# A change to a kernel

A Trainium2 kernel in raw Bass. Each change is traced through the code before it is run; then its result is given, and at the end why.

## The inputs

From the reference program:

~~~python
D_MODEL = 1024
BATCH = 1
SEQ = 256
DEPTH = 2
GRID_W = 64
CTX_LEN = 256
NORM_EPS = 1e-6
A_HEADS = 4
A_DK = 128
A_DV = 128
A_CONV = 5
A_CHUNK = 64
B_HEADS = 8
B_Q_RANK = 384
B_KV_RANK = 256
B_NOPE = 64
B_ROPE = 32
B_DV = 64
B_QBLOCK = 128
ROPE_THETA = 10000.0
C_HEADS = 16
C_DH = D_MODEL // C_HEADS
WIN_R = 8
WIN_C = 16
D_FF = 2816
N_EXPERTS = 8
TOP_K = 2
D_FF_EXPERT = 3584
N_EVEN = (DEPTH + 1) // 2
N_ODD = DEPTH // 2
IN_SPLITS = (A_HEADS * A_DK, A_HEADS * A_DK, A_HEADS * A_DV, A_HEADS * A_DV, 2 * A_HEADS, 2 * A_HEADS, B_Q_RANK, B_KV_RANK, B_ROPE)
IN_DIM = sum(IN_SPLITS)
MIX_OUT = A_HEADS * A_DV + B_HEADS * B_DV
kernel_name = 'hybrid_gdn_mla_nat_moe_dit'
F32 = jnp.float32
_drawn_inputs = setup_inputs
def setup_inputs(seed: int = 0) -> dict:
    key = jax.random.key(seed)
    ks = iter(list(jax.random.split(key, 40)))
    D = D_MODEL
    nrm = lambda shape, scale: jax.random.normal(next(ks), shape, F32) * scale
    gain = lambda shape: 1.0 + 0.02 * jax.random.normal(next(ks), shape, F32)
    dt = jnp.exp(jax.random.uniform(next(ks), (N_EVEN, 2, A_HEADS), F32, math.log(1e-3), math.log(1e-1)))
    return {
        'x': nrm((BATCH, SEQ, D), 1.0),
        'c': nrm((BATCH, D), 1.0),
        'ctx': nrm((BATCH, CTX_LEN, D), 1.0),
        'c_ctx': nrm((D,), 1.0),
        'ada_w': nrm((DEPTH, D, 6 * D), 0.5 * D ** -0.5),
        'ada_b': nrm((DEPTH, 6 * D), 0.01),
        'norm_g': gain((DEPTH, 2, D)),
        'ev_w_in': nrm((N_EVEN, D, IN_DIM), D ** -0.5),
        'ev_conv_w': nrm((N_EVEN, A_CONV, 2 * A_HEADS * A_DK + A_HEADS * A_DV), A_CONV ** -0.5),
        'ev_a_log': jnp.log(jax.random.uniform(next(ks), (N_EVEN, 2, A_HEADS), F32, 1.0, 16.0)),
        'ev_dt_bias': dt + jnp.log(-jnp.expm1(-dt)),
        'ev_gdn_norm_g': gain((N_EVEN, A_DV)),
        'ev_q_norm_g': gain((N_EVEN, B_Q_RANK)),
        'ev_w_uq': nrm((N_EVEN, B_Q_RANK, B_HEADS * (B_NOPE + B_ROPE)), B_Q_RANK ** -0.5),
        'ev_kv_norm_g': gain((N_EVEN, B_KV_RANK)),
        'ev_w_ukv': nrm((N_EVEN, B_KV_RANK, B_HEADS * (B_NOPE + B_DV)), B_KV_RANK ** -0.5),
        'ev_w_out': nrm((N_EVEN, MIX_OUT, D), MIX_OUT ** -0.5),
        'ev_ffn_wg': nrm((N_EVEN, D, D_FF), D ** -0.5),
        'ev_ffn_wu': nrm((N_EVEN, D, D_FF), D ** -0.5),
        'ev_ffn_wd': nrm((N_EVEN, D_FF, D), D_FF ** -0.5),
        'od_w_qkv': nrm((N_ODD, D, 3 * D), D ** -0.5),
        'od_rpb': nrm((N_ODD, C_HEADS, 2 * WIN_R - 1, 2 * WIN_C - 1), 0.1),
        'od_w_out': nrm((N_ODD, D, D), D ** -0.5),
        'od_router': nrm((N_ODD, D, N_EXPERTS), D ** -0.5),
        'od_exp_wg': nrm((N_ODD, N_EXPERTS, D, D_FF_EXPERT), D ** -0.5),
        'od_exp_wu': nrm((N_ODD, N_EXPERTS, D, D_FF_EXPERT), D ** -0.5),
        'od_exp_wd': nrm((N_ODD, N_EXPERTS, D_FF_EXPERT, D), D_FF_EXPERT ** -0.5),
        'final_norm_g': gain((D,)),
    }
def setup_inputs(seed=0):
    import zlib
    import numpy as np
    out = dict(_drawn_inputs(seed))
    spreads = {}
    factors = {'ev_a_log': 2.788,
     'ev_gdn_norm_g': 38.884,
     'ev_q_norm_g': 8.0,
     'ev_kv_norm_g': 8.0,
     'od_rpb': 45.304,
     'final_norm_g': 10.055}
    for name, (base, spread) in spreads.items():
        noise = np.random.default_rng([zlib.crc32(name.encode()), seed]).standard_normal(out[name].shape)
        drawn = base * np.exp(spread * noise) if base else spread * noise
        out[name] = __import__('jax').numpy.asarray(drawn.astype(out[name].dtype))
    for name, factor in factors.items():
        out[name] = (out[name] * factor).astype(out[name].dtype)
    return out
~~~

## The kernel

This version passes the check below. Parts that the changes do not touch are left out, as marked.

~~~python
import math
from contextlib import ExitStack
import concourse.bass as bass
import numpy as np
from concourse import mybir
P = 128
D = 1024
KB = D // P
L = 256
NT = 2 * L // P
T = 2 * L
EPS = 1e-6
# ... lines 13 to 22 left out
E, FFE = 8, 3584
# ... lines 24 to 31 left out
GROUP = 448
RING_E, SLOT_E = 8, 8 * GROUP
# ... lines 34 to 72 left out
def build(nc, A, out):
# ... lines 74 to 76 left out
    with ctx:
# ... lines 78 to 91 left out
        ZS = sb("ZS", [P, NT, 512], parts=[(0, NT * 512)])
        YB = sb("YB", [P, 4, T], parts=[(0, 4 * T)])
        XT = sb("XT", [P, 3840], parts=[(0, 3840)])
        CM = sb("CM", [P, N_CONST, P])
        CS = sb("CS", [P, 384])
        WM = sb("WM", [P, GRID_W])
        MOD = sb("MOD", [P, 3, 512])
# ... lines 99 to 163 left out
        DINV, EINV = ([[cut(4, P) for _ in range(2)] for _ in range(2)] for _ in range(2))
# ... lines 165 to 196 left out
        HET = ZS[:, :, :].rearrange("p a b -> p (a b)")[:, 0:14 * P].rearrange("p (q k t) -> p q k t", q=2, k=7)
        HE = [CM[:, 1:8, :].rearrange("p a b -> p (a b)"), MOD[:, :, :].rearrange("p a b -> p (a b)")[:, 0:2 * GROUP]]
# ... lines 199 to 231 left out
        PS = ctx.enter_context(nc.psum_tensor("PS", [P, 8, 512], f32))
# ... lines 233 to 259 left out
        def chunk(key, shape, source, free, place=None):
            first.setdefault(key, len(stream))
            stream.append((shape, source, free))
            slot_of.append((slot_of[-1] + 2) % RING if place is None else place)
# ... lines 264 to 331 left out
        def unit(key, stage, at, c, view, free, place=None):
            unit_of[key] = len(units)
            w = view(slot(c, stream[c][0] or (KB, 512)))
            high = place if place is not None else WH[stage][at % 2][:, 0:int(np.prod(w.shape[1:]))]
# ... lines 336 to 376 left out
        NGR, NPAIR = FFE // GROUP, FFE // (2 * GROUP)
        NUP, NDN = 2 * NPAIR, 2 * NPAIR
        NEC = 2 * NUP + NDN
        SLOTS_E = RING_E + 2
        PAIRED = E - 1
        ROUNDS = [(0, 1)] + [(w, 2) for w in range(1, PAIRED, 2)] + [(w, 1) for w in range(PAIRED, E)]
        LAST_PAIR = PAIRED - 2
        ORDER = {}
        for nx in (1, 2):
            order = [(s, part, u) for s in range(2) for part in range(2) for u in range(2)]
            for s in range(2, nx * NPAIR + 2):
                order += [(s - 2, "down", i) for i in range(2)]
                if s < nx * NPAIR:
                    order += [(s, part, u) for part in range(2) for u in range(2)]
            ORDER[nx] = order
        def slot_number(w, i):
            if w < PAIRED:
# ... lines 394 to 396 left out
        for w, nx in ROUNDS:
# ... lines 398 to 400 left out
        RAISED = [NEC // RING_E * PAIRED - len(range(i, NEC * PAIRED, SLOTS_E)) for i in range(RING_E)]
        def chunk_at(w, i):
            if isinstance(w, int) and w < PAIRED:
# ... lines 404 to 418 left out
        gu_mm, dn_mm = sem("gate_up_mm"), sem("expert_down_mm")
# ... lines 420 to 467 left out
        e_grp, e_silu, e_h, e_htr, e_htev, e_y, e_sc, e_add, e_zero = (sem(n) for n in (
# ... lines 469 to 477 left out
        def _(sp):
            def everywhere(ap, n):
                return bass.AP(tensor=ap.tensor, offset=0, ap=[[0, P], [1, n]])
            def load_ada_b(l):
                rows = A["ada_b"][l:l + 1, :].rearrange("o (g c n) -> (o c) g n", g=3, c=4)
                for r in range(2):
                    sp.dma_start(BADD[r:r + 97:32, :, :], rows).then_inc(s_bias, 16)
# ... lines 485 to 575 left out
            def used(w, nx, i):
                s, part, _ = ORDER[nx][i]
                if part == "down":
                    sp.wait_ge(dn_mm, 2 * NPAIR * w + 2 * s + 2)
                elif part:
                    sp.wait_ge(e_grp, NGR * w + 2 * s + 2)
                else:
                    sp.wait_ge(gu_mm, NPAIR * w + s + 1)
            def load(at, e, p, part, u):
                if part == "down":
                    sp.dma_start(expert_slot(at), wd[e, p, :, SLOT_E * u:SLOT_E * u + SLOT_E]).then_inc(arrived_e[at], 16)
                else:
                    sp.dma_start(expert_slot(at), (wg, wu)[u][e, part, p, :, :]).then_inc(arrived_e[at], 16)
# ... lines 589 to 595 left out
            for w, nx in ROUNDS:
                for i in range(NEC * nx):
# ... lines 598 to 602 left out
                    if w == PAIRED and i < RING_E:
                        sp.nop().then_inc(arrived_e[at], 16 * RAISED[at])
                    s, part, u = ORDER[nx][i]
                    load(at, w + s % nx, s // nx, part, u)
            sp.wait_ge(rt_tab, 2)
            waves = sp.value_load(RI[0:1, 0:1], min_val=E, max_val=WAVES)
            with sp.If(waves > E):
                with sp.Fori(E, waves) as w:
                    e = sp.value_load(RI[0:1, bass.ds(w - E + 1, 1)], min_val=0, max_val=E - 1)
                    for i in range(NEC):
                        if i < RING_E:
                            s, part, _ = ORDER[1][i - RING_E]
                            assert part == "down" or s == NPAIR - 1
                            sp.wait_ge(*((dn_mm, 2 * NPAIR * (w - 1) + 2 * s + 2) if part == "down" else
                                         (e_grp, NGR * (w - 1) + 2 * s + 2)))
# ... lines 618 to 625 left out
        def _(pool):
# ... lines 627 to 660 left out
            pool.nop().then_inc(done["pool"], 1)
# ... lines 662 to 673 left out
            pool.nop().then_inc(x_ok, 1)
# ... lines 675 to 681 left out
            pool.nop().then_inc(done["pool"], 1)
# ... lines 683 to 719 left out
            pool.nop().then_inc(done["pool"], 1)
# ... lines 721 to 734 left out
            pool.nop().then_inc(done["pool"], 1)
        @block.scalar
        def _(act):
# ... lines 738 to 766 left out
            def x_high(i, nt0, nxt):
                act.wait_ge(norm_ev, nt0 + i + 1)
                tile = slice(i * P, i * P + P)
# ... lines 770 to 794 left out
            act.nop().then_inc(done["act"], 1)
# ... lines 796 to 842 left out
            act.nop().then_inc(done["act"], 1)
# ... lines 844 to 851 left out
            act.nop().then_inc(done["act"], 1)
# ... lines 853 to 865 left out
            act.nop().then_inc(done["act"], 1)
# ... lines 867 to 886 left out
            act.nop().then_inc(done["act"], 1)
            def attention(pairs, base, pm, pt, depth, scale):
# ... lines 889 to 910 left out
                act.nop().then_inc(done["act"], 1)
# ... lines 912 to 917 left out
            def expand(s):
                for d in dirs:
# ... lines 920 to 922 left out
                    for q in D_PARTS[d]:
                        r = slice(32 * q, 32 * q + 32)
# ... lines 925 to 927 left out
            act.nop().then_inc(done["act"], 1)
# ... lines 929 to 934 left out
            def level_ready(l, s):
                for d in dirs:
# ... lines 937 to 939 left out
                    for r in range(0, P, 2 * n):
                        rows, cols = slice(r, r + n), slice(r + n, r + 2 * n)
                        last = act.activation(DIR[d]["Y"][rows, :, cols], of[rows, :, cols], ACT.Copy)
# ... lines 943 to 946 left out
            for s in range(NT):
                level_ready(6, s)
                for d in dirs:
# ... lines 950 to 953 left out
                    for h in range(4):
                        hs = slice(h * DK, h * DK + DK)
# ... lines 956 to 983 left out
            act.nop().then_inc(done["act"], 1)
# ... lines 985 to 989 left out
            for t in range(NT):
                tile = slice(t * P, t * P + P)
# ... lines 992 to 999 left out
            act.nop().then_inc(done["act"], 1)
# ... lines 1001 to 1026 left out
            for _ in ("out0", "norm1"):
                act.nop().then_inc(done["act"], 1)
# ... lines 1029 to 1046 left out
            act.nop().then_inc(done["act"], 1)
# ... lines 1048 to 1058 left out
                               scale=1.0 / D).then_inc(norm_sd, 1)
            def normed_2(i):
                act.wait_ge(norm_rstd, 4 + i // 2)
                if i >= 2:
                    act.wait_ge(norm_tr, 8 + i - 1)
                act.activation(XN2[i % 2], X[:, i, :], ACT.Copy, scale=SS[:, 16 + i:17 + i]).then_inc(xn_ready, 1)
            two_squares_2(0)
            normed_2(0)
            normed_2(1)
            two_squares_2(1)
            x_high(0, 8, "qkv")
            normed_2(2)
            x_high(1, 8, "qkv")
            normed_2(3)
            act.wait_ge(down_mm, NDOWN + 7)
            make_high("qkv", 1)
            x_high(2, 8, "qkv")
            for _ in ("down", "norm2"):
                act.nop().then_inc(done["act"], 1)
            after = {2 * j: [("qkv", j + 2)] for j in range(6)}
            after |= {12: [("qkv4", 0)], 14: [("qkv4", 1), ("qkv5", 0)], 18: [("qkv5", 1)]}
            for i in range(0, 24, 2):
                act.wait_ge(qkv_mm, i + 1)
                to, of = qkv_place(i)
                act.activation(to, of, ACT.Copy).then_inc(qkv_ev[0], 1)
                for key in after.get(i, ()):
                    make_high(*key)
                if i == 0:
                    x_high(3, 8, "qkv")
            act.wait_ge(qkv_ev[0], 12)
            act.nop().then_inc(done["act"], 1)
            begin(act, "act", "natt")
            act.dma_start(FG, everywhere(A["final_norm_g"], D)).then_inc(s_fg, 16)
            attention(N_PAIRS, NM, PC, PCT, 2, DH ** -0.5)
            begin(act, "act", "out1")
            act.activation(SS[:, 20:21], EPSC[:, 0:1], ACT.Sqrt)
            def square(i):
                act.wait_ge(out_ev, 2 * NT + 2 + i + 1)
                seq(act.activation(QB[:, 0:D], X[:, i, :], ACT.Square, accum_out=SS[:, i:i + 1]))
            def token_columns(i, a):
                act.wait_ge(norm_tr, 12 + i + 1)
                act.activation(fT[:, 4 * a:4 * a + 4, i * P:i * P + P],
                               PS[:, 4 + 2 * i + a, :].rearrange("p (k t) -> p k t", k=4), ACT.Copy).then_inc(ft_act, 1)
            square(0)
            token_columns(0, 0)
            token_columns(0, 1)
            token_columns(1, 1)
            square(1)
            act.activation(SS[:, 8:10], SS[:, 0:2], ACT.Sqrt, bias=EPSC[:, 0:1], scale=1.0 / D).then_inc(norm_sd, 1)
            act.wait_ge(norm_rstd, 6)
            for i in range(2):
                act.activation(X[:, 2 + i, :], X[:, i, :], ACT.Copy, scale=SS[:, 16 + i:17 + i]).then_inc(xn_ready, 1)
            act.wait_ge(xn_ready, 14)
            act.wait_ge(rt_ev, GAP_EV)
            act.activation(RTB[:, 80:82], RTB[:, 82:84], ACT.Exp).then_inc(rt_e, 1)
# ... lines 1114 to 1120 stand in the diff
                        act.wait_ge(e_h, NGR * w + max(0, s - 1))
                    act.activation(SE[0:64, s % 2, :], PS[64:P, 2 + s % 2, 0:GROUP], ACT.Silu)
# ... lines 1123 to 1130 stand in the diff
                    if s == 1:
                        if not opening:
# ... lines 1133 to 1150 stand in the diff
                act.wait_ge(fin_x, i + 1)
                seq(act.activation(QB[:, 0:D], X[:, i, :], ACT.Square, accum_out=SS[:, i:i + 1]))
                act.activation(SS[:, 8 + i:9 + i], SS[:, i:i + 1], ACT.Sqrt, bias=EPSC[:, 0:1],
                               scale=1.0 / D).then_inc(fin_sd, 1)
        @block.vector
        def _(dve):
            def seq(ins, count=[0]):
                count[0] += 1
                ins.then_inc(dve_seq, 1)
                dve.wait_ge(dve_seq, count[0])
            def end(ins):
                ins.then_inc(done["dve"], 1)
            dve.memset(EPSC[:, 0:1], EPS)
            dve.memset(EPSC[:, 1:2], EPS * DK)
            dve.memset(EPSC[:, 2:3], EPS * DK * 32 * 32)
            dve.memset(EPSC[:, 3:4], EPS * 32 * 32)
            dve.memset(BADD, 0.0).then_inc(bias_zero, 1)
            seq(dve.memset(SEL2, 0.0))
            for v in range(2):
                dve.memset(SEL2[:, v, v:v + 1], 1.0)
            dve.wait_ge(sm_tr, 1)
            end(dve.tensor_copy(SM[:, :], PS[:, 7, 0:P]))
            dve.wait_ge(done["dve"], 1)
            def ada_rows(l, g):
                dve.wait_ge(ada_mm, 12 * l + 4 * g + 4)
                dve.tensor_tensor(MOD[:, g, :], PS[:, 4 + g, :], BADD[:, g, :], ALU.add).then_inc(mod_rows, 1)
            def ada_columns(l, g):
                dve.wait_ge(ada_tr, 3 * l + g + 1)
                v = PS[:, 4 + g, :].rearrange("p (j c q) -> p j c q", j=4, c=4)
                seq(dve.tensor_copy(MT[:, g, :, :, :], v[:, :, :, 0:2]))
            def ada_norm(l, which):
                sh, sc = ((0, 0), (0, 2)) if which == 0 else ((1, 2), (2, 0))
                ng = SM[:, R_NG + (2 * l + which) * KB:R_NG + (2 * l + which + 1) * KB]
                for r in range(2):
                    for c in range(2):
                        to = slice(4 * c, 4 * c + 4)
                        dve.scalar_tensor_tensor(AB[:, which, r, 0, to], MT[:, sc[0], :, sc[1] + c, r], 1.0,
                                                 ng[:, to], ALU.add, ALU.mult)
                        last = dve.tensor_copy(AB[:, which, r, 1, to], MT[:, sh[0], :, sh[1] + c, r])
                return last
            begin(dve, "dve", "norm0")
            dve.wait_ge(norm_sd, 1)
            dve.reciprocal(SS[:, 16:16 + NT], SS[:, 8:8 + NT]).then_inc(norm_rstd, 1)
            def raw_columns(i):
                dve.wait_ge(norm_tr, i + 1)
                for a in range(2):
                    last = dve.tensor_copy(hT[:, 4 * a:4 * a + 4, i * P:i * P + P],
                                           PS[:, 2 * (i % 2) + a, :].rearrange("p (k t) -> p k t", k=4))
                last.then_inc(norm_ev, 1)
            for i in range(NT):
                raw_columns(i)
            dve.wait_ge(s_bias, 32)
            ada_rows(0, 0)
            ada_columns(0, 0)
# ... lines 1205 to 1219 left out
            dve.nop().then_inc(done["dve"], 1)
# ... lines 1221 to 1238 left out
            dve.nop().then_inc(done["dve"], 1)
# ... lines 1240 to 1275 left out
            dve.nop().then_inc(done["dve"], 1)
# ... lines 1277 to 1300 left out
            dve.nop().then_inc(done["dve"], 1)
# ... lines 1302 to 1310 left out
            rs, ts = slice(NOPE, QD), slice(QD, P)
            def turn_blocks(q):
                r = slice(32 * q, 32 * q + 32)
# ... lines 1314 to 1335 left out
            dve.nop().then_inc(done["dve"], 1)
            def attention(pairs, base, pm, both_heads, between, out_of, scale):
# ... lines 1338 to 1373 left out
                dve.nop().then_inc(done["dve"], 1)
# ... lines 1375 to 1385 left out
            dve.nop().then_inc(done["dve"], 1)
# ... lines 1387 to 1391 left out
            def expand(s):
                for d in dirs:
# ... lines 1394 to 1396 left out
                    for q in E_PARTS[d]:
                        r = slice(32 * q, 32 * q + 32)
                        last = dve.transpose(EINV[d][s % 2][r, :, r], MS[r, 4 * v:4 * v + 4, 96:P])
                    last.then_inc(g_exe, 1)
            def negated(to, d, i, rows, cols):
                of = PS[:, 4 * d + i, :].rearrange("p (h n) -> p h n", h=4)
                return dve.tensor_scalar(to[rows, :, cols], of[rows, :, cols], -1.0, None, ALU.mult)
            def level5(s):
                for d in dirs:
                    dve.wait_ge(g_upd, level(5, d, s))
                    for r in D_BLOCKS[d]:
                        last = negated(DINV[d][s % 2], d, 3, slice(r + 32, r + 64), slice(r, r + 32))
                    for r in E_BLOCKS[d]:
                        last = negated(EINV[d][s % 2], d, 2, slice(r, r + 32), slice(r + 32, r + 64))
# ... lines 1411 to 1414 left out
            for s in range(NT):
# ... lines 1416 to 1427 left out
                for d in dirs:
                    dve.wait_ge(g_upd, level(6, d, s))
                    first_, second = slice(0, 64), slice(64, P)
                    to, rows, cols = (EINV[0][s % 2], first_, second) if d == 0 else (DINV[1][s % 2], second, first_)
                    negated(to, d, 3, rows, cols).then_inc(g_inv, 1)
# ... lines 1433 to 1438 left out
                        dve.tensor_copy(b["S"], PS[:, 4 * d, :].rearrange("p (h n) -> p h n", h=4)).then_inc(g_So, 1)
# ... lines 1440 to 1443 left out
                            last = dve.scalar_tensor_tensor(b["S"][:, h, :], b["S"][:, h, :], EG[:, d, 2, t, h:h + 1],
                                                            PS[:, 4 * d, h * DK:h * DK + DK], ALU.mult, ALU.add)
# ... lines 1446 to 1455 left out
            dve.nop().then_inc(done["dve"], 1)
# ... lines 1457 to 1461 left out
            for t in range(NT):
                for h in range(4):
                    hs = slice(h * DK, h * DK + DK)
# ... lines 1465 to 1472 left out
            dve.nop().then_inc(done["dve"], 1)
            def add_out(stage, base, nt, between={}):
                dve.wait_ge(gates_in, 96 if stage == "out0" else 224)
                for i in range(2 * nt):
                    n, t = i // nt, i % nt
                    cols = slice(512 * n, 512 * n + 512)
# ... lines 1479 to 1497 left out
            def tile_low(i, nt0):
                tile = slice(i * P, i * P + P)
# ... lines 1500 to 1518 left out
            dve.nop().then_inc(done["dve"], 1)
            dve.nop().then_inc(done["dve"], 1)
# ... lines 1521 to 1539 left out
            def ada_half_rows(G):
                half = slice(64 * (G % 2), 64 * (G % 2) + 64)
# ... lines 1542 to 1565 left out
            dve.nop().then_inc(done["dve"], 1)
# ... lines 1567 to 1573 left out
            for t in range(NT):
                for n in range(2):
                    dve.wait_ge(down_mm, NDOWN + 2 * t + n)
                    cols = slice(512 * n, 512 * n + 512)
# ... lines 1578 to 1591 left out
            dve.nop().then_inc(done["dve"], 1)
            dve.nop().then_inc(done["dve"], 1)
# ... lines 1594 to 1601 left out
            dve.nop().then_inc(done["dve"], 1)
# ... lines 1603 to 1649 left out
            dve.nop().then_inc(rt_ev, 1)
# ... lines 1651 to 1671 left out
            select(0, slice(0, 1), 0, 2)
# ... lines 1673 to 1675 left out
            for tier, rows in enumerate(EXTRA_ROWS):
                last = dve.tensor_scalar(RFB[:, tier, 0:E], CNT, float(rows), None, ALU.is_gt)
# ... lines 1678 to 1685 left out
            dve.nop().then_inc(e_add, 8)
            dve.memset(YE[1], 0.0)
            for buf in HE:
# ... lines 1689 to 1699 left out
            select(0, slice(0, 1), 1, 1)
            dve.memset(WR[:, :, WAVES:WAVES + 1], -1.0)
            seq(dve.memset(WG[:, :, WAVES:WAVES + 1], 0.0))
            select(1, slice(WAVES, WAVES + 1), 1, 1)
# ... lines 1704 to 1714 left out
                for e in range(1, E):
                    seq(dve.tensor_tensor(ORD[:, e:e + 1], ORD[:, e - 1:e], OV[:, e - 1:e], ALU.add))
                seq(dve.tensor_reduce(RF[:, 0:1], OV, AX.X, ALU.add))
                seq(dve.tensor_scalar(RF[:, 0:1], RF[:, 0:1], float(E), None, ALU.add))
            def overflow_rows():
                for j in range(J):
                    ins = dve.scalar_tensor_tensor(OH[:, j, :], ORD, float(j), OV, ALU.is_equal, ALU.mult)
                seq(ins)
                ins = dve.tensor_tensor(EX, OH, each(CM[:, IOTA, 0:8]), ALU.mult)
                for t in range(2):
                    dve.scalar_tensor_tensor(PR[t], each(RK[:, t, :]), float(1 - P), OH, ALU.add, ALU.mult)
                    ins = dve.tensor_tensor(PG[t], each(WT[:, t, :]), OH, ALU.mult)
                seq(ins)
            def overflow_tables():
                dve.tensor_reduce(RF[:, 1:1 + J], EX, AX.X, ALU.add)
                for t in range(2):
                    dve.tensor_reduce(WG[:, t, E:WAVES], PG[t], AX.X, ALU.add)
                    ins = dve.tensor_reduce(WR[:, t, E:WAVES], PR[t], AX.X, ALU.add)
                seq(ins)
                for t in range(2):
                    dve.tensor_scalar(WR[:, t, E:WAVES], WR[:, t, E:WAVES], -1.0, None, ALU.add)
                for tier, rows in enumerate(EXTRA_ROWS):
                    seq(dve.tensor_scalar(OV, CNT, float(P + rows), None, ALU.is_gt))
                    for j in range(J):
                        ins = dve.scalar_tensor_tensor(OH[:, j, :], ORD, float(j), OV, ALU.is_equal, ALU.mult)
                    seq(ins)
                    seq(dve.tensor_reduce(RFB[:, tier, E:WAVES], OH, AX.X, ALU.add))
                dve.tensor_copy(RIB[:, :, E:], RFB[:, :, E:]).then_inc(rt_tab, 1)
                dve.tensor_copy(RI[:, 0:4], RF[:, 0:4]).then_inc(rt_tab, 1)
            def add_scattered(n, by, last=False):
                for i in range(4):
                    cols = slice(512 * (i % 2), 512 * (i % 2) + 512)
                    dve.wait_ge(e_sc, 4 * n + by * (i + 1))
                    v = PS[:, SCB[i], :]
                    dve.tensor_tensor(v, v, GE[:, cols], ALU.mult).then_inc(e_add, by)
                    dve.wait_ge(e_add, 8 * n + (i + 1 if last else by * (2 * i + 1)))
                    ins = dve.tensor_tensor(X[:, i // 2, cols], X[:, i // 2, cols], v, ALU.add)
                    if not last:
                        ins.then_inc(e_add, by)
                    elif i % 2:
                        ins.then_inc(fin_x, 1)
            def take_down(w, s, nx):
                x, at = s % nx, 2 * NPAIR * w + 2 * s
                for g, bank, r0 in ((1, 7, 64), (0, 6, 0)):
                    ya, of = YA[:, 2 * x + g, :], PS[:, bank, :]
                    dve.wait_ge(dn_mm, at + 2 - g)
                    if s >= nx:
                        dve.wait_ge(e_y, at + 2 - 2 * nx)
                    if s < nx:
                        last = dve.tensor_copy(ya, of)
                    elif s < nx * (NPAIR - 1):
                        last = dve.tensor_tensor(ya, ya, of, ALU.add)
                    else:
                        for n in range(2):
# ... lines 1769 to 1774 stand in the diff
                    for half in range(2):
                        take_rows(0, half, half, 4 * w + 2 * half + 2)
                    dve.wait_ge(e_tr, w)
                    select(0, own, 1, 1)
                    select(1, slice(WAVES, WAVES + 1), 1, 1)
                for s in range(NPAIR * nx):
                    if s == 1 and not opening:
# ... lines 1782 to 1794 stand in the diff
                        dve.wait_ge(e_tr, w + nx)
                        for kind in range(2):
                            for x in range(2):
                                select(x, slice(w + nx + x, w + nx + x + 1), kind, 2)
                    if s in between:
                        between[s]()
                if following:
                    for i in range(4):
                        half, x = i // 2, i % 2
                        take_rows(x, half, 2 * x + half, 4 * w + 4 * nx + 2 + 2 * i)
                take_down(w, NPAIR * nx - 1, nx)
            for w, nx in ROUNDS[0:-1]:
                wave(w, nx, following=w < LAST_PAIR, opening=w == 0,
                     between={1: overflow_order, 2: overflow_rows, 3: overflow_tables} if w == 0 else {})
            dve.wait_ge(rt_tab, 2)
            waves = dve.value_load(RI[0:1, 0:1], min_val=E, max_val=WAVES)
            with dve.Fori(PAIRED, waves) as w:
                wave(w, 1, own=bass.ds(w, 1))
            dve.wait_ge(e_add, 8 * waves)
            add_scattered(waves, 1, last=True)
            dve.wait_ge(fin_x, 2)
            dve.wait_ge(s_fg, 16)
            for t in range(2):
                dve.wait_ge(fin_sd, t + 1)
                seq(dve.reciprocal(SS[:, 16 + t:17 + t], SS[:, 8 + t:9 + t]))
                dve.scalar_tensor_tensor(X[:, t, :], X[:, t, :], SS[:, 16 + t:17 + t], FG, ALU.mult,
                                         ALU.mult).then_inc(fin_ok, 1)
        @block.tensor
        def _(pe):
            mm = pe.matmul
            def end():
                pe.nop().then_inc(done["pe"], 1)
            def ident(n=P):
                return CM[0:n, IDENT, 0:n]
            pe.wait_ge(s_rows, 96)
            pe.wait_ge(s_ident, 16)
            pe.transpose(PS[:, 7, 0:P], ROWSB[:, :], ident()).then_inc(sm_tr, 1)
            pe.wait_ge(sm_tr, 1)
            end()
            def ada_products(l, i):
                g, q = i // 4, i % 4
                w = wait_chunk(pe, first[f"ada{l}_{i}"])
                for k in range(2):
                    for c in range(4):
                        last = mm(PS[32 * c:32 * c + 32, 4 + g, :], ST[:, 2 * q + k, :],
                                  w[:, k, 512 * c:512 * c + 512], start=(q + k == 0), stop=(q == 3 and k == 1),
                                  tile_position=(0, 32 * c))
                last.then_inc(ada_mm, 1)
            def ada_between(stage, n):
                l, which = ADA_IN.get((stage, n), (0, ()))
                for i in which:
                    ada_products(l, i)
            def ada_columns(l, g):
                pe.wait_ge(mod_rows, 2 * g + 5 if l else g + 1)
                for j in range(4):
# ... lines 1850 to 1880 left out
            def two_blocks(j, ks, of):
                _, w, high, _, _ = units[unit_of["win", j]]
                for k in ks:
                    xh, xl = x_parts("win", k, slice(0, T))
                    for b in range(2):
                        cols = slice(b * P, b * P + P)
# ... lines 1887 to 1908 left out
            for b in range(4, 12):
                high, low = unit_parts(pe, ("win", b // 2))
                pe.wait_ge(cin_ready, b - 3)
                blk = slice((b % 2) * P, (b % 2) * P + P)
                split_mm(PS[:, b % 4, :], lambda k: ((high[:, k, blk], low[:, k, blk]), x_parts("win", k, slice(0, T))),
# ... lines 1914 to 1918 left out
            def by_tokens(key, x_of, n, free, done_mm, between=None):
                for half in range(2):
# ... lines 1921 to 1923 left out
                    for t in range(NT):
                        if half == 0 and free(t):
                            pe.wait_ge(*free(t))
                        last = split_mm(PS[:, t, 0:n],
                                        lambda k: (x_of(k, slice(t * P, t * P + P)),
# ... lines 1929 to 1942 left out
            def l2_rows(b):
# ... lines 1944 to 1946 left out
                for i in (b, b + 1):
                    if i >= 2:
                        pe.wait_ge(l2_ok, i - 1)
                    r = slice(32 * (i % 4), 32 * (i % 4) + 32)
# ... lines 1951 to 1977 left out
            for v in range(2 * NT):
                t, d = v // 2, v % 2
                tc = slice(t * P, t * P + P)
# ... lines 1981 to 2128 left out
            for s in range(NT):
                for d in dirs:
                    b, t = DIR[d], TILE_OF[d][s]
                    tc = slice(t * P, t * P + P)
# ... lines 2133 to 2174 left out
            def first_half(half, t):
                high, low = unit_parts(pe, ("out00", half))
                return split_mm(PS[:, t, :], lambda k: (mixed_parts(k, slice(t * P, t * P + P)),
# ... lines 2178 to 2213 left out
            def up_products(f, c0, c1):
                for u in range(2):
                    last = high_first(("up", f), PS[:, 2 * (f % 2) + u, c0:c1], lambda w, k: w[:, k, u, :], slice(c0, c1))
# ... lines 2217 to 2254 left out
            for j in range(NDOWN):
                high, low = unit_parts(pe, ("down", j))
                pe.wait_ge(h2_low, j + 1)
                for t in (2, 3, 0, 1) if j == 0 else range(NT):
                    if j == 0:
                        pe.wait_ge(*((up_ev, FF // P), (up_ev, FF // P), (up_ev, FF // P - 2), (mod_rows, 9))[t])
                    for n in range(2):
                        tile, cols = slice(t * P, t * P + P), slice(512 * n, 512 * n + 512)
# ... lines 2263 to 2281 left out
            for i in range(16):
# ... lines 2283 to 2293 left out
                blk = slice((i % 2) * P, (i % 2) * P + P)
                high_first(("qkv", i // 2), PS[:, i % 4, 0:n], lambda w, k: w[:, k, blk], slice(0, n)).then_inc(qkv_mm, 1)
# ... lines 2296 to 2300 left out
            def scores(h, a, t, n):
                rs = slice(64 * a, 64 * a + 64)
# ... lines 2303 to 2309 left out
                    last = mm(PS[:, i, :], OC[:, k, t * P:t * P + P], w[:, k, :], start=(k == 0), stop=(k == KB - 1))
                last.then_inc(out_mm, 1)
            for t in range(2):
                pe.wait_ge(out_ev, 2 * NT + 2 + t + 1)
                for k in range(KB):
                    last = pe.transpose(PS[:, 4 + 2 * t + k // 4, (k % 4) * P:(k % 4) * P + P], X[:, t, k * P:k * P + P],
                                        ident())
                last.then_inc(norm_tr, 1)
                if t == 0:
                    pe.wait_ge(rt_ev, WEIGHTS_EV)
                    mm(PS[:, 2, 32:40], ONE[:, :], RTB[:, 320:328], start=True, stop=True).then_inc(rt_mm, 1)
            pe.wait_ge(ft_act, 2)
            for t in range(2):
                if t:
                    pe.wait_ge(ft_act, 3)
                    pe.wait_ge(norm_ev, 13)
                for k in range(KB):
                    last = mm(PS[0:E, 0, t * P:t * P + P], RW[:, k, :], fT[:, k, t * P:t * P + P], start=(k == 0),
                              stop=(k == KB - 1))
            last.then_inc(rt_mm, 1)
            pe.wait_ge(rt_ev, LOGITS_EV)
            for t in range(2):
                last = pe.transpose(PS[:, 1, 8 * t:8 * t + 8], LGT[:, t * P:t * P + P], ident(E))
            last.then_inc(rt_mm, 1)
            pe.wait_ge(rt_ev, CHOICE_EV)
            mm(PS[:, 2, 0:16], CM[:, SUP, :], SELM[:, :, :].rearrange("p t e -> p (t e)"), start=True, stop=False)
            mm(PS[:, 2, 8:16], ONE[:, :], SELM[:, 0, :], start=False, stop=True).then_inc(rk_mm, 1)
            mm(PS[:, 3, 16:24], ONE[:, :], SELM[:, 0, :], start=True, stop=False)
            mm(PS[:, 3, 16:24], ONE[:, :], SELM[:, 1, :], start=False, stop=True).then_inc(rk_mm, 1)
            pe.wait_ge(rk_mm, 2)
            end()
            def arrive(w, nx, *key):
                where, n, view = chunk_at(w, ORDER[nx].index(key))
                pe.wait_ge(where, n)
                return view
            def gather(x, half, bank):
                for k in range(4 * half, 4 * half + 4):
                    for t in range(2):
                        last = mm(PS[:, bank, (k % 4) * P:(k % 4) * P + P], X[:, 2 + t, k * P:k * P + P],
                                  SEL[:, 2 * x + t, :], start=(t == 0), stop=(t == 1))
                last.then_inc(e_gmm, 2)
            def scatter(w, nx, by):
                pe.wait_ge(e_y, 2 * NPAIR * w)
                for t in range(2):
                    for c in range(2):
                        for x in range(nx):
                            last = mm(PS[:, SCB[2 * t + c], :], SELT[:, 2 * x + t, :], YE[x][:, 512 * c:512 * c + 512],
                                      start=(x == 0), stop=(x == nx - 1))
                        last.then_inc(e_sc, by)
            pe.wait_ge(e_sel, 2)
            pe.wait_ge(xn_ready, 14)
            gather(0, 0, 0)
            gather(0, 1, 1)
            pe.wait_ge(rt_ev, KINDS_EV)
            pe.nop().then_inc(e_sc, 4)
# ... lines 2365 to 2372 stand in the diff
                    last.then_inc(e_htr, 1)
                def gate_up(x, c, part, wgu):
                    for k in range(4):
                        for u in range(2):
                            last = mm(PS[64 * u:64 * u + 64, c, 0:GROUP], XGS[x][:, 4 * part + k, 0:64],
                                      wgu[u][:, k, GROUP * c:GROUP * c + GROUP],
                                      start=(part + k == 0), stop=(part == 1 and k == 3))
                            if part and c + k + u == 0:
                                last.then_inc(gu_mm, 1)
                    return last
                def extra_rows(x, tier, parts):
                    r0 = EXTRA_ROWS[tier]
                    for k in range(KB):
                        for c in range(2):
                            for u in range(2):
                                at = 64 - 64 * u + 32 * ((tier + c) % 2)
                                mm(PS[at:at + 32, 2 + c, 0:GROUP], XGS[x][:, k, r0:r0 + 32],
                                   parts[k // 4][u][:, k % 4, GROUP * c:GROUP * c + GROUP],
                                   start=(k == 0), stop=(k == KB - 1), tile_position=(0, at))
                def down(s):
                    pe.wait_ge(e_htev, NPAIR * w + s + 1)
                    if not (opening and s == 0):
                        pe.wait_ge(e_y, 2 * NPAIR * w + 2 * s)
                    def rows(bank, r0):
                        for i in range(2):
                            half = arrive(w, nx, s, "down", i).rearrange("p (a n) -> p a n", n=512)
                            for a in range(7):
                                k, n = (7 * i + a) // 2, (7 * i + a) % 2
                                last = mm(PS[64 * n:64 * n + 64, bank, :], HET[:, s % 2, k, r0:r0 + 64], half[:, a, :],
                                          start=(k == 0), stop=(k == 6))
                                if bank == 6 and i + a == 0:
                                    last.then_inc(dn_mm, 1)
                        return last
                    with pe.If(more[s % nx] > 0):
                        rows(7, 64)
                    rows(6, 0).then_inc(dn_mm, 1)
                if own:
                    pe.wait_ge(e_sel, 4 * w + 2)
                    pe.wait_ge(e_h, NGR * w)
                    for half in range(2):
                        gather(0, half, half)
                for s in range(NPAIR * nx):
                    x = s % nx
                    parts = []
                    for part in range(2):
                        if s + part == 0:
                            pe.wait_ge(e_gev, 2 if opening else 4 * w + 2 if own else 4 * w + 8)
                        parts.append([arrive(w, nx, s, part, u).rearrange("p (k n) -> p k n", k=4) for u in range(2)])
                        if s and part == 0:
                            pe.wait_ge(e_h, NGR * w + 2 * s - 1)
                        if part:
                            with pe.If(more[x] > 0):
                                extra_rows(x, 0, parts)
                            with pe.If(most[x] > 0):
                                extra_rows(x, 1, parts)
                        last = gate_up(x, 0, part, parts[part])
                        if part:
                            last.then_inc(e_grp, 1)
                        if s and part == 0:
                            pe.wait_ge(e_h, NGR * w + 2 * s)
                        if s + part == 0 and (own or opening):
                            pe.wait_ge(e_gev, 4 * w + 4)
                        last = gate_up(x, 1, part, parts[part])
                        if part:
                            last.then_inc(e_grp, 1)
                        if s == 0 and part and not opening:
                            scatter(w, 2, nx)
                        if s == 1 and part == 0:
                            if not opening:
                                pe.wait_ge(e_add, 8 * w + 8 * nx)
                            pe.wait_ge(e_sel, 4 * w + 4 * nx)
# ... lines 2444 to 2450 stand in the diff
                    if s:
                        down(s - 1)
                if following:
                    pe.wait_ge(e_sel, 4 * w + 4 * nx + 4)
# ... lines 2455 to 2462 stand in the diff
            for w, nx in ROUNDS[0:-1]:
# ... lines 2464 to 2469 stand in the diff
                more, most = ([pe.value_load(RIB[0:1, tier, bass.ds(w, 1)], min_val=0, max_val=1)] for tier in range(2))
                wave(w, 1, more, most, own=True)
            scatter(waves, 1, 1)
_CONSTS = ("masks", "rope", "window")
_INS = ("x", "c", "ctx", "c_ctx", "ada_w", "ada_b", "norm_g", "ev_w_in", "ev_conv_w", "ev_a_log", "ev_dt_bias",
        "ev_gdn_norm_g", "ev_q_norm_g", "ev_w_uq", "ev_kv_norm_g", "ev_w_ukv", "ev_w_out", "ev_ffn_wg", "ev_ffn_wu",
        "ev_ffn_wd", "od_w_qkv", "od_rpb", "od_w_out", "od_router", "od_exp_wg", "od_exp_wu", "od_exp_wd",
        "final_norm_g")
def by_chunk(w):
    n = FFE // (2 * GROUP)
    blocks = np.asarray(w).reshape(E, 2, 4, P, n, 2 * GROUP)
    return blocks.transpose(0, 1, 4, 3, 2, 5).reshape(E, 2, n, P, SLOT_E)
def kernel(**inputs):
    import concourse.bacc as bacc
    from concourse.bass_utils import run_bass_kernel_spmd
    nc = bacc.Bacc("TRN2", target_bir_lowering=False, num_devices=1, dynamic_dma_scratch_size=1024)
    inputs |= {n: by_chunk(inputs[n]) for n in ("od_exp_wg", "od_exp_wu")}
    arrays, A = {}, {}
    for name, a in list(zip(_CONSTS, constants())) + [(n, inputs[n]) for n in _INS]:
        a = np.ascontiguousarray(a)
        arrays[f"in_{name}"] = a
        A[name] = nc.dram_tensor(f"in_{name}", a.shape, mybir.dt.from_np(a.dtype), kind="ExternalInput").ap()
    out = nc.dram_tensor("out", (1, L, D), mybir.dt.float32, kind="ExternalOutput").ap()
    build(nc, A, out)
    r = run_bass_kernel_spmd(nc, [arrays], core_ids=[0])
    return r.results[0]["out"]
~~~

## The check

Each version is built for the chip and then run in the instruction-level simulator with its race detector on. The run must end, and the outputs must be finite and agree with the reference within bounds. A version can fail by a data race, a semaphore race, a deadlock, NaN or inf, wrong values, a read of memory that it has not written, or a refusal by the build. The simulator fills memory that was never written with NaN and refuses most reads of bytes that still belong to an earlier tile.

## Change 1, to the kernel above

~~~diff
--- before.py
+++ after.py
@@ -1114,7 +1114,7 @@
             act.wait_ge(rt_e, 1)
             act.nop().then_inc(done["act"], 1)
             act.wait_ge(e_zero, 1)
-            def wave(w, nx, opening=False):
+            def wave(w, nx, opening=False, alone=False):
                 def silu(s):
                     act.wait_ge(e_grp, NGR * w + s + 1)
                     if not (opening and s < 2):
@@ -1123,8 +1123,7 @@
                     act.activation(SE[64:P, s % 2, :], PS[0:64, s % 2, 0:GROUP], ACT.Silu).then_inc(e_silu, 1)
                 def hidden_columns(s):
                     act.wait_ge(e_htr, NPAIR * w + s + 1)
-                    if not (opening and s < 2):
-                        act.wait_ge(dn_mm, 2 * NPAIR * w + max(0, 2 * s - 2))
+                    act.wait_ge(dn_mm, 2 * NPAIR * w + max(0, 2 * s - 2))
                     act.activation(HET[:, s % 2, :, :].rearrange("p a b -> p (a b)"),
                                    PS[:, 4:6, :].rearrange("p a b -> p (a b)")[:, 0:7 * P], ACT.Copy).then_inc(e_htev, 1)
                 for s in range(NPAIR * nx):
@@ -1133,18 +1132,19 @@
                             act.wait_ge(e_sc, 4 * w + 4 * nx)
                         act.wait_ge(e_tr, w + nx)
                         act.activation(SELT, PS[:, 6, :].rearrange("p (a b) -> p a b", a=4), ACT.Copy).then_inc(e_trev, nx)
-                    if s:
+                    if s and alone:
                         hidden_columns(s - 1)
                     silu(2 * s)
                     silu(2 * s + 1)
-                hidden_columns(NPAIR * nx - 1)
+                if alone:
+                    hidden_columns(NPAIR * nx - 1)
             for w, nx in ROUNDS:
                 if w < PAIRED:
                     wave(w, nx, w == 0)
             act.wait_ge(rt_tab, 2)
             waves = act.value_load(RI[0:1, 0:1], min_val=E, max_val=WAVES)
             with act.Fori(PAIRED, waves) as w:
-                wave(w, 1)
+                wave(w, 1, alone=True)
             act.nop().then_inc(done["act"], 1)
             act.activation(SS[:, 20:21], EPSC[:, 0:1], ACT.Sqrt)
             for i in range(2):
@@ -1769,6 +1769,16 @@
                             rs = slice(64 * n, 64 * n + 64)
                             last = dve.tensor_tensor(YE[x][r0:r0 + 64, 512 * n:512 * n + 512], ya[rs, :], of[rs, :], ALU.add)
                     last.then_inc(e_y, 1)
+            def hidden_columns(w, s, opening):
+                dve.wait_ge(e_h, NGR * w + 2 * s + 2)
+                if not (opening and s < 2):
+                    dve.wait_ge(dn_mm, 2 * NPAIR * w + max(0, 2 * s - 2))
+                for j in range(4):
+                    for i in range(4):
+                        hidden, rows = slice(32 * j, 32 * j + 32), slice(32 * i, 32 * i + 32)
+                        last = dve.transpose(HET[hidden, s % 2, :, rows],
+                                             HE[s % 2][rows, 224 * j:224 * j + 224].rearrange("p (q k) -> p k q", k=7))
+                last.then_inc(e_htev, 1)
             def wave(w, nx, own=None, following=False, between={}, opening=False):
                 if own is not None:
                     select(0, own, 0, 2)
@@ -1782,13 +1792,15 @@
                         add_scattered(w, nx)
                     for c in range(2):
                         dve.wait_ge(e_silu, NGR * w + 2 * s + c + 1)
-                        if c == 0 and not (opening and s < 2):
+                        if c == 0 and own is not None:
                             dve.wait_ge(e_htr, NPAIR * w + max(0, s - 1))
                         to = HE[s % 2][:, GROUP * c:GROUP * c + GROUP]
                         for r0, of, n in ((64, 0, 64),) if c == 0 else ((64, 32, 32), (96, 0, 32)):
                             dve.tensor_tensor(to[r0:r0 + n, :], SE[of:of + n, c, :], PS[of:of + n, 2 + c, 0:GROUP], ALU.mult)
                         dve.tensor_tensor(to[0:64, :], SE[64:P, c, :], PS[64:P, c, 0:GROUP],
                                           ALU.mult).then_inc(e_h, 1)
+                    if own is None:
+                        hidden_columns(w, s, opening)
                     if s:
                         take_down(w, s - 1, nx)
                     if s == 1 and following:
@@ -2365,8 +2377,7 @@
             def wave(w, nx, more, most, own=False, following=False, opening=False):
                 def columns(s):
                     pe.wait_ge(e_h, NGR * w + 2 * s + 2)
-                    if not (opening and s == 0):
-                        pe.wait_ge(e_htev, NPAIR * w + s)
+                    pe.wait_ge(e_htev, NPAIR * w + s)
                     for j in range(7):
                         last = pe.transpose(PS[:, 4 + j // 4, (j % 4) * P:(j % 4) * P + P],
                                             HE[s % 2].rearrange("p (i k) -> p k i", k=7)[:, j, :], ident())
@@ -2444,7 +2455,7 @@
                             for t in range(4):
                                 last = pe.transpose(PS[:, 6, t * P:t * P + P], SEL1[:, t, :], ident())
                             last.then_inc(e_tr, nx)
-                        if part == 0 and s:
+                        if part == 0 and s and own:
                             columns(s - 1)
                     if s == 1:
                         pe.wait_ge(e_trev, w + nx)
@@ -2455,8 +2466,10 @@
                     pe.wait_ge(e_h, NGR * w + 2 * NPAIR * nx - 1)
                     gather(0, 0, 0)
                     gather(1, 0, 2)
-                columns(NPAIR * nx - 1)
+                if own:
+                    columns(NPAIR * nx - 1)
                 if following:
+                    pe.wait_ge(e_h, NGR * w + 2 * NPAIR * nx)
                     gather(0, 1, 1)
                     gather(1, 1, 3)
                 down(NPAIR * nx - 1)
@@ -2464,6 +2477,7 @@
                 more, most = ([pe.value_load(RIB[0:1, tier, e:e + 1], min_val=0, max_val=1) for e in range(w, w + nx)]
                               for tier in range(2))
                 wave(w, nx, more, most, following=w < LAST_PAIR, opening=w == 0)
+            pe.nop().then_inc(e_htr, NPAIR * PAIRED)
             pe.wait_ge(rt_tab, 2)
             waves = pe.value_load(RI[0:1, 0:1], min_val=E, max_val=WAVES)
             with pe.Fori(PAIRED, waves) as w:
~~~

### Trace

1. The diff in order.
 - ACT `wave` gains `alone`; `hidden_columns` loses its opening guard and runs only with `alone=True`. It touches `HET`, banks 4 and 5, `e_htr`, `e_htev`, `dn_mm`.
 - The ACT `Fori` wave passes `alone=True`.
 - DVE gains `hidden_columns(w, s, opening)`: 16 transposes from `HE[s % 2]` to `HET[:, s % 2]`, waits on `e_h` and `dn_mm`, one `e_htev`.
 - The DVE `e_htr` wait stays only for `own`; the new function is called when `own is None`.
 - PE `columns` always waits on `e_htev`, and is called only for `own`.
 - PE adds a wait on `e_h` before the second pair of gathers.
 - A PE nop adds `NPAIR * PAIRED` to `e_htr` before the `Fori`.

2. Constants. `FFE // GROUP` = 8 = NGR; NPAIR = 4; PAIRED = 7. ROUNDS = (0,1), (1,2), (3,2), (5,2), (7,1). The static waves are the first four; w = 7 and up run in the loop.

3. Does the transpose give the same layout? The old PE form takes `"p (i k) -> p k i"`, k=7: `HET[i, q, j, token] = HE[token, 7i + j]`. The new one, for hidden block j, reads `HE[rows, 224 * j:224 * j + 224]` as `"p (q k) -> p k q"`, element (p, k, q) = HE[p, 224j + 7q + k]. It goes to partition 32j + q, row k, column 32i + p. Since 7(32j + q) + k = 224j + 7q + k, the two agree. Check j = 3, q = 31, k = 6: 672 + 217 + 6 = 895, the last column of 896. The 16 (i, j) pairs cover 128 partitions and 128 tokens. Layout closes.

4. Is the operand legal? Input shape is [32, 7, 32], output [32, 7, 32]; each 32-element inner run is one block. `dve.transpose(EINV[d][s % 2][r, :, r], MS[r, 4 * v:4 * v + 4, 96:P])` shows several blocks in one call. The Trainium skill's VectorE page gives the DVE transpose as independent 32×32 blocks, SBUF to SBUF, which fits. New here are the inner step of 7 elements and an output quadrant that differs from the input's. With one source, the rule on two SBUF inputs in different quadrants does not apply; partitions come from dim 0 only on both sides. The Trainium skill does not state a step limit for this instruction. The dtypes of ZS, CM and MOD are set in `sb`, left out; `HE` is transposed against `CM` and `HET` is multiplied with f32 weights, so nothing printed speaks for a mismatch. A small residual risk stays.

5. Read after write on HE. For c = 0 and 1 the last product does `.then_inc(e_h, 1)`; after pair s the count is 8w + 2s + 2, exactly what `dve.wait_ge(e_h, NGR * w + 2 * s + 2)` takes. Only DVE raises `e_h`, and earlier products sit in the strict FIFO before the incrementing one. The same-engine RAW, which the DRAIN alone would not cover, has its semaphore wait.

6. Write after read on HE: with the `e_htr` wait gone, may pair s + 2 overwrite `HE[s % 2]` while transposes still read it? PE `down(s)` waits `e_htev >= 4w + s + 1`, raised by the last transpose of s. DVE `take_down(w, s, nx)` in iteration s + 1 waits for `dn_mm`, hence for that down. So iteration s + 2 follows completion. Across waves the final `take_down(w, NPAIR * nx - 1, nx)` does the same.

7. Write after read on HET. `down(s)` raises `dn_mm` twice, ending at 8w + 2s + 2. For pair s the wait is 8w + 2s − 2, the end of `down(s - 2)`. w = 1: s = 0 waits 8, all of wave 0; s = 4 waits 14, end of down(2); s = 7 waits 20, end of down(5). At s < 2 in the opening wave nothing has read HET. Could older users of ZS still be running, since DVE now writes after pair 0 instead of ACT after PE's columns(0)? DVE has waited `e_silu`, so ACT and PE are both inside wave 0 by then. Any other alias of ZS is in lines left out; no printed line shows a live one.

8. Deadlock, DVE against PE. PE iteration s runs gate/up of s (needs `e_h` up to 8w + 2s, products of s − 1), then `down(s - 1)`, needing `e_htev` 4w + s and `e_y` 8w + 2s − 2. DVE iteration s runs products, transposes of s (needing down(s − 2), at the end of PE iteration s − 1), then `take_down(s - 1)`.
 Opening: DVE s = 0 transposes freely, `e_htev` = 1. s = 1: transposes, then waits for down(0), which needs `e_trev`, given by ACT at its s = 1 after `e_tr`; PE gives `e_tr` in part 0. No cycle.
 w = 1, s = 1: `add_scattered` needs the scatter of PE iteration 0; PE's `e_add` wait in iteration 1 follows. Middle s = 4: DVE waits 14, PE finished down(2) at the end of iteration 3.
 Last, s = 7, following: the transposes need down(5); `take_rows` needs gathers, which need `e_h` only; then PE `down(7)` needs `e_htev` 12, already given, and `take_down` ends it. Closed.

9. Gathers at the end. The removed `columns(NPAIR * nx - 1)` used to wait `e_h >= 8w + 8nx` before banks 1 and 3 were overwritten. The new `pe.wait_ge(e_h, NGR * w + 2 * NPAIR * nx)` has that value: w = 0 gives 8, w = 3 gives 40. The first pair, banks 0 and 2, keeps its wait one lower. Closed.

10. Other waits lost with PE columns. In iteration s it waited `e_h` 8w + 2s, which `gate_up(x, 1, ...)` already has. Its `e_htev` wait guarded banks 4 and 5 against ACT, which no longer reads them in static waves. Scatter's banks come from `SCB`, left out; if they include 4 and 5, `add_scattered` is their reader, and PE waits `e_add` in each such wave before moving on. The earlier fT reads of banks 4 to 7 lie behind `ft_act` 2 and 3 and `norm_ev` 13.

11. ACT running ahead. `silu(s)` waits `e_grp` and `e_h >= NGR * w + max(0, s - 1)`, so SE slot s % 2 is free and its PSUM input complete. SELT is rewritten only after `e_sc >= 4w + 4nx` and `e_tr`; the lost `e_htr` wait served neither. Closed.

12. `e_htev` from two engines. DVE gives 4 + 8 + 8 + 8 = 28, every one awaited by a PE down in the static waves. ACT's first is in w = 7, after `e_htr >= 29`, which follows PE's `columns(0)` with `e_htev >= 28`. PE down(0) then waits 29, which only ACT can reach. The increments are ordered.

13. `e_htr`. Static waves now give none; the nop supplies 28. DVE w = 7, s = 0 and 1 wait 28, s = 2 waits 29, s = 3 waits 30. ACT s = 0 waits 29, after columns(0). For w = 8 the base is 32 = 28 + 4. The Trainium skill's PSUM page warns that a nop increment is no completion signal; here 28 stands for no PE read at all, as the HE readers before w = 7 were DVE's own transposes, complete by step 6. Later increments are attached to transposes behind the nop on the same queue.

14. HET hand-over at w = 7: ACT waits `dn_mm >= 56`, every static down, each after DVE's `e_htev`. ACT s = 2 waits 58, end of down(0) of that wave. Banks 4 and 5 in w = 7: `columns(0)` stands after the `e_add` wait of s = 1. Closed.

15. Unwritten bytes. The transposes read rows 0 to 127 of HE; the products write rows 0:64 and 64:128 for both c, over all 896 columns, the same bytes PE read before.

16. Weighing. Layout, counts, hand-over and cycles all close. The riskiest access is the DVE write to `HET[hidden, s % 2, :, rows]`, closed by `dve.wait_ge(dn_mm, 2 * NPAIR * w + max(0, 2 * s - 2))`; reuse of HE closes through `take_down`. What remains is the stepped cross-quadrant transpose and unseen aliases of ZS. The forecast is that the run passes.

Verdict before the run: it passes the check (chance of passing: 84 in 100).

### Result

The version passed the check. It also gave the right result on a Trainium2 chip.

## Why change 1 passed

A near version failed with a data race:

~~~text
PsumBankConflict: PSUM bank conflict (core 0): PE WRITE(PS) and the earlier Activation READ(PS) both use PSUM bank 1, partitions 0-31, and nothing orders them: the earlier instruction is Activation instruction #544 and engine PE is only synchronized with Activation instructions through #542.
Prior Instruction I-2562 : ACT Activation out=[dt.float32@QB_set+398784:[[6144, 64], [1, 448]]] in=[dt.float32@PS_set+512:[[4096, 64], [1, 448]], 0, 1, 0] func=ActivationFunctionType.Silu  update:S[expert_silu]++1
[cut]
~~~

From that version to this one:

~~~diff
--- before.py
+++ after.py
@@ -2470,4 +2470,5 @@
                     columns(NPAIR * nx - 1)
                 if following:
+                    pe.wait_ge(e_h, NGR * w + 2 * NPAIR * nx)
                     gather(0, 1, 1)
                     gather(1, 1, 3)
~~~

The place most easily broken is the end of a wave with `following`. `gather(0, 1, 1)` overwrites PSUM bank 1, which the last odd `silu` reads through `PS[0:64, s % 2, 0:GROUP]`.

In the kernel before the change, `columns(NPAIR * nx - 1)` stood before this gather and waited for `e_h` at 8w + 8nx. DVE's last product comes after `e_silu`, so that count proves ACT's reads done. The change puts `columns` under `if own:`, and with it that wait leaves the static waves. What remains is `NGR * w + 2 * NPAIR * nx - 1`, which covers only the c = 0 product and banks 0 and 2.

The near version shows the result: PE's write to bank 1 against ACT's Silu read at `PS_set+512` on 64 partitions, with PE synchronized only through #542 and the read being #544. That fits one `silu`, two activations, too few; the PE instruction is not named, likely the `gather(0, 1, 1)` group.

`pe.wait_ge(e_h, NGR * w + 2 * NPAIR * nx)` restores the order: 8, 24 and 40 for w = 0, 1, 3. The deciding rule, that an engine may not touch a 32-partition quadrant of a bank while another does, is the PSUM page's and the message's. The ordering comes from the code.

The trace in hindsight. The forecast was right. Step 9 decided it: it saw that the removed `columns` call carried a wait of 8w + 8nx and that the new PE wait has the same value, though it did not name the ACT Silu read of bank 1 behind it. One clause of step 8 is false, without effect on the forecast: the last gathers do not need `e_h` only, since `pe.wait_ge(e_sel, 4 * w + 4 * nx + 4)` also stands before them. The other steps hold.

The chip result settles step 4's doubt about the stepped transpose into another quadrant. Steps 4, 7 and 10 leaned on left-out lines: the dtypes set in `sb`, other aliases of `ZS`, and the banks in `SCB`. The pass found no fault from them.

To carry over. When a block moves to another engine, list the waits it contained and find which later writes relied on them. Here a PE wait on the last product also protected the next gather's PSUM bank from ACT's read.
